# A change to a kernel

A Trainium2 kernel in Tile for eight cores. Each change is traced through the code before it is run; then its result is given, and at the end why.

## The reference

~~~python
import jax, jax.numpy as jnp
from jax import lax
import numpy as np
D_MODEL = 1024
BATCH = 1
SEQ = 2048
DEPTH = 1
CONV_WIDTH = D_MODEL
CONV_KERNEL = 31
HEAD_DIM = 64
N_Q_HEADS = 16
N_KV_HEADS = 4
GROUP = N_Q_HEADS // N_KV_HEADS
ATTN_WIDTH = N_Q_HEADS * HEAD_DIM
KV_WIDTH = N_KV_HEADS * HEAD_DIM
WINDOW = 128
BLOCK = 128
ROPE_THETA = 10000.0
RMS_EPS = 1e-5
LN_EPS = 1e-5
N_BRANCHES = 2
SECTION_WIDTHS = (
    2 * CONV_WIDTH,
    CONV_WIDTH,
    ATTN_WIDTH,
    KV_WIDTH,
    KV_WIDTH,
    ATTN_WIDTH,
    N_BRANCHES * D_MODEL,
)
SPLIT_POINTS = tuple(int(v) for v in np.cumsum(SECTION_WIDTHS)[:-1])
IN_WIDTH = sum(SECTION_WIDTHS)
kernel_name = "hybrid_conformer_conv_swa_sink_gated_block"
def rmsnorm(x, g):
    xf = x.astype(jnp.float32)
    y = xf * lax.rsqrt(jnp.mean(xf * xf, axis=-1, keepdims=True) + RMS_EPS)
    return (y * g.astype(jnp.float32)).astype(x.dtype)
def layernorm(x, g, b):
    xf = x.astype(jnp.float32)
    mu = jnp.mean(xf, axis=-1, keepdims=True)
    var = jnp.mean(jnp.square(xf - mu), axis=-1, keepdims=True)
    y = (xf - mu) * lax.rsqrt(var + LN_EPS)
    return (y * g.astype(jnp.float32) + b.astype(jnp.float32)).astype(x.dtype)
def rope(t, pos):
    inv_freq = ROPE_THETA ** (-jnp.arange(0, HEAD_DIM, 2, dtype=jnp.float32) / HEAD_DIM)
    ang = pos.astype(jnp.float32)[:, None] * inv_freq[None, :]
    cos = jnp.cos(ang)[None, :, None, :]
    sin = jnp.sin(ang)[None, :, None, :]
    tf = t.astype(jnp.float32)
    t1, t2 = jnp.split(tf, 2, axis=-1)
    out = jnp.concatenate([t1 * cos - t2 * sin, t2 * cos + t1 * sin], axis=-1)
    return out.astype(t.dtype)
def conformer_conv(glu_in, w_dw, b_dw, ln_g, ln_b):
    a, b = jnp.split(glu_in, 2, axis=-1)
    h = a * jax.nn.sigmoid(b)
    h = lax.conv_general_dilated(
        h, w_dw[:, None, :].astype(h.dtype), window_strides=(1,),
        padding=[(CONV_KERNEL - 1, 0)],
        dimension_numbers=("NWC", "WIO", "NWC"),
        feature_group_count=CONV_WIDTH) + b_dw
    h = layernorm(h, ln_g, ln_b)
    return jax.nn.silu(h)
def sliding_window_attention(q, k, v, sinks):
    B, S = q.shape[0], q.shape[1]
    nb = S // BLOCK
    qb = q.reshape(B, nb, BLOCK, N_KV_HEADS, GROUP, HEAD_DIM)
    def band(t):
        tb = t.reshape(B, nb, BLOCK, N_KV_HEADS, HEAD_DIM)
        prev = jnp.pad(tb, ((0, 0), (1, 0), (0, 0), (0, 0), (0, 0)))[:, :-1]
        return jnp.concatenate([prev, tb], axis=2)
    kb, vb = band(k), band(v)
    scores = jnp.einsum("bnqhgd,bnkhd->bnhgqk", qb, kb).astype(jnp.float32) * (HEAD_DIM ** -0.5)
    qi = jnp.arange(BLOCK)[:, None]
    kj = jnp.arange(2 * BLOCK)[None, :]
    rel = qi + BLOCK - kj
    in_window = (rel >= 0) & (rel < WINDOW)
    key_pos = jnp.arange(nb)[:, None, None] * BLOCK - BLOCK + kj[None]
    mask = in_window[None] & (key_pos >= 0)
    scores = jnp.where(mask[None, :, None, None], scores, jnp.float32(-1e30))
    sink = sinks.astype(jnp.float32).reshape(N_KV_HEADS, GROUP)[None, None, :, :, None, None]
    m = jnp.maximum(jnp.max(scores, axis=-1, keepdims=True), sink)
    p = jnp.exp(scores - m)
    denom = jnp.sum(p, axis=-1, keepdims=True) + jnp.exp(sink - m)
    probs = (p / denom).astype(v.dtype)
    out = jnp.einsum("bnhgqk,bnkhd->bnqhgd", probs, vb)
    return out.reshape(B, S, ATTN_WIDTH)
def setup_float32(seed: int = 0) -> dict:
    key = jax.random.key(0)
    ks = jax.random.split(key, 13)
    f32 = jnp.float32
    x = jax.random.normal(ks[0], (BATCH, SEQ, D_MODEL), f32)
    norm_g = 1.0 + 0.02 * jax.random.normal(ks[1], (DEPTH, D_MODEL), f32)
    w_in = jax.random.normal(ks[2], (DEPTH, D_MODEL, IN_WIDTH), f32) * D_MODEL ** -0.5
    conv_dw_w = jax.random.normal(ks[3], (DEPTH, CONV_KERNEL, CONV_WIDTH), f32) * CONV_KERNEL ** -0.5
    conv_dw_b = 0.02 * jax.random.normal(ks[4], (DEPTH, CONV_WIDTH), f32)
    conv_ln_g = 1.0 + 0.02 * jax.random.normal(ks[5], (DEPTH, CONV_WIDTH), f32)
    conv_ln_b = 0.02 * jax.random.normal(ks[6], (DEPTH, CONV_WIDTH), f32)
    w_conv_out = jax.random.normal(ks[7], (DEPTH, CONV_WIDTH, D_MODEL), f32) * CONV_WIDTH ** -0.5
    attn_sinks = 0.5 * jax.random.normal(ks[8], (DEPTH, N_Q_HEADS), f32)
    w_attn_out = jax.random.normal(ks[9], (DEPTH, ATTN_WIDTH, D_MODEL), f32) * ATTN_WIDTH ** -0.5
    w_out = jax.random.normal(ks[10], (DEPTH, D_MODEL, D_MODEL), f32) * D_MODEL ** -0.5
    final_norm_g = 1.0 + 0.02 * jax.random.normal(ks[11], (D_MODEL,), f32)
    return {"x": x, "norm_g": norm_g, "w_in": w_in, "conv_dw_w": conv_dw_w,
            "conv_dw_b": conv_dw_b, "conv_ln_g": conv_ln_g, "conv_ln_b": conv_ln_b,
            "w_conv_out": w_conv_out, "attn_sinks": attn_sinks, "w_attn_out": w_attn_out,
            "w_out": w_out, "final_norm_g": final_norm_g}
def reference_float32(x, norm_g, w_in, conv_dw_w, conv_dw_b, conv_ln_g, conv_ln_b,
              w_conv_out, attn_sinks, w_attn_out, w_out, final_norm_g):
    B, S = x.shape[0], x.shape[1]
    pos = jnp.arange(S, dtype=jnp.int32)
    for l in range(DEPTH):
        h = rmsnorm(x, norm_g[l])
        proj = jnp.einsum("bsd,de->bse", h, w_in[l])
        glu_in, conv_gate, q, k, v, attn_gate, merge_logits = jnp.split(proj, SPLIT_POINTS, axis=-1)
        c = conformer_conv(glu_in, conv_dw_w[l], conv_dw_b[l], conv_ln_g[l], conv_ln_b[l])
        y_conv = jnp.einsum("bsc,cd->bsd", c * jax.nn.silu(conv_gate), w_conv_out[l])
        q = rope(q.reshape(B, S, N_Q_HEADS, HEAD_DIM), pos)
        k = rope(k.reshape(B, S, N_KV_HEADS, HEAD_DIM), pos)
        v = v.reshape(B, S, N_KV_HEADS, HEAD_DIM)
        a = sliding_window_attention(q, k, v, attn_sinks[l])
        y_attn = jnp.einsum("bsa,ad->bsd", a * jax.nn.silu(attn_gate), w_attn_out[l])
        gates = jax.nn.sigmoid(merge_logits)
        g_conv, g_attn = jnp.split(gates, 2, axis=-1)
        merged = g_conv * y_conv + g_attn * y_attn
        x = x + jnp.einsum("bsd,de->bse", merged, w_out[l])
    return rmsnorm(x, final_norm_g)
_drawn_inputs = setup_float32
def setup_float32(seed=0):
    import zlib
    import numpy as np
    out = dict(_drawn_inputs(seed))
    spreads = {}
    factors = {'norm_g': 8.0,
     'conv_dw_b': 25.215,
     'conv_ln_g': 108.55,
     'conv_ln_b': 106.38,
     'attn_sinks': 200.0,
     'final_norm_g': 22.616}
    for name, (base, spread) in spreads.items():
        noise = np.random.default_rng([zlib.crc32(name.encode()), seed]).standard_normal(out[name].shape)
        drawn = base * np.exp(spread * noise) if base else spread * noise
        out[name] = __import__('jax').numpy.asarray(drawn.astype(out[name].dtype))
    for name, factor in factors.items():
        out[name] = (out[name] * factor).astype(out[name].dtype)
    return out
def setup_inputs():
    return {k: jnp.asarray(v).astype(jnp.bfloat16) for k, v in setup_float32(0).items()}
def reference(**inputs):
    out = reference_float32(**{k: v.astype(jnp.float32) for k, v in inputs.items()})
    return jax.tree.map(lambda v: v.astype(jnp.bfloat16), out)
~~~

## The kernel

This version passes the check below.

~~~python
import contextlib
import ml_dtypes
import numpy as np
import concourse.bass as bass
import concourse.tile as tile
from concourse import mybir
from concourse.libnrt import PhysicalAddress, logical_to_physical_core_id
from concourse.replica_groups import get_dma_mask_from_physical
BF = mybir.dt.bfloat16
F32 = mybir.dt.float32
U32 = mybir.dt.uint32
ACT = mybir.ActivationFunctionType
ALU = mybir.AluOpType
AX = mybir.AxisListType
P = 128
D = 1024
S = 2048
R = 256
KT = 8
HALO = 128
ROWS = R + HALO
GPAD = 292
HN = 286
C_GATE, C_Q, C_K, C_V, C_AG, C_MC, C_MA = 2048, 3072, 4096, 4352, 4608, 5632, 6656
def input_shard_spec():
    return {}
def _tables():
    pos = np.arange(S, dtype=np.float32)
    inv = (10000.0 ** (-np.arange(0, 64, 2, dtype=np.float32) / 64)).astype(np.float32)
    ang = pos[None, :] * inv[:, None]
    cos = np.tile(np.cos(ang), (4, 1)).astype(np.float32)
    sin = np.tile(np.sin(ang), (4, 1)).astype(np.float32)
    perm = np.zeros((P, P), np.float32)
    for m in range(P):
        if m % 64 < 32:
            perm[m + 32, m] = -1.0
        else:
            perm[m - 32, m] = 1.0
    ident = np.eye(P, dtype=np.float32)
    q = np.arange(P)[:, None]
    j = np.arange(P)[None, :]
    upper = (j > q).astype(np.float32)
    m32 = (np.arange(P)[:, None] % 32 == np.arange(32)[None, :]).astype(np.float32) * 0.5
    consts = np.concatenate([ident, perm, upper.T, m32], axis=1).astype(ml_dtypes.bfloat16)
    sel = np.stack([(np.arange(P)[:, None] % n) == (np.arange(P)[None, :] % n) for n in (64, 32)], axis=1).astype(np.float32) / D
    core = np.zeros((8, P, 2), np.float32)
    core[:7, :, 0] = 1.0
    core[0, :, 1] = -1e30
    return cos, sin, consts, upper, core, sel
def kernel(tc, ins, outs):
    nc = tc.nc
    V, A, G, PE = nc.vector, nc.scalar, nc.gpsimd, nc.tensor
    cos_np, sin_np, consts_np, upper_np, core_np, sel_np = _tables()
    consts_d = nc.inline_tensor(consts_np, name="consts_tab")
    cos_d = nc.inline_tensor(cos_np, name="cos_tab")
    sin_d = nc.inline_tensor(sin_np, name="sin_tab")
    upper_d = nc.inline_tensor(upper_np.astype(np.uint32), name="upper_tab")
    sel_d = nc.inline_tensor(sel_np, name="sel_tab")
    core_d = nc.inline_tensor(core_np, name="core_tab")
    x_d = ins["x"].rearrange("b s d -> (b s) d")
    w_in = ins["w_in"].rearrange("o (kt p) e -> p (o kt) e", p=P)
    out_d = outs[0].rearrange("b s d -> (b s) d")
    ET = mybir.EngineType
    with contextlib.ExitStack() as es:
        cpool = es.enter_context(tc.tile_pool(name="const", bufs=1))
        apool = es.enter_context(tc.tile_pool(name="act", bufs=1))
        tpool = es.enter_context(tc.tile_pool(name="tmp", bufs=2))
        wpool = es.enter_context(tc.tile_pool(name="w", bufs=7))
        ps = es.enter_context(tc.tile_pool(name="ps", bufs=4, space=bass.MemoryType.PSUM))
        ps2 = es.enter_context(tc.tile_pool(name="ps2", bufs=3, space=bass.MemoryType.PSUM))
        ps3 = es.enter_context(tc.tile_pool(name="ps3", bufs=1, space=bass.MemoryType.PSUM))
        dpool = es.enter_context(tc.tile_pool(name="dram", bufs=1, space=bass.MemoryType.DRAM))
        def psum(shape, dt=F32):
            return ps.tile(shape, dt, name="mm", tag="mm")
        def psum2(shape, dt=F32):
            return ps2.tile(shape, dt, name="at", tag="at")
        def psum3(shape, dt=F32):
            return ps3.tile(shape, dt, name="tp", tag="tp")
        def ftmp(n=R, dt=F32):
            return tpool.tile([P, n], dt, name="f", tag="f", bufs=6)
        order = ["b0", "a0", "b1", "a1", "kv", "q0", "q1", "g0", "mc0", "g1", "mc1", "c0", "ma0", "c1", "ma1",
                 "wa0", "wa1", "wc0", "wc1", "wo0", "wo1"]
        w_src = {"b0": 1024, "b1": 1536, "a0": 0, "a1": 512, "kv": C_K, "q0": C_Q, "q1": C_Q + 512, "g0": C_AG, "g1": C_AG + 512,
                 "c0": C_GATE, "c1": C_GATE + 512, "mc0": C_MC, "mc1": C_MC + 512, "ma0": C_MA, "ma1": C_MA + 512}
        w_out3 = {"wa": "w_attn_out", "wc": "w_conv_out", "wo": "w_out"}
        chunks = {}
        def load(nm, parts=1):
            t = wpool.tile([P, KT, 512], BF, name="wch", tag="wch")
            if nm in w_src:
                src = w_in[:, :, w_src[nm]:w_src[nm] + 512]
            else:
                src = ins[w_out3[nm[:2]]].rearrange("o (t p) e -> p (o t) e", p=P)[:, :, int(nm[2]) * 512:int(nm[2]) * 512 + 512]
            n = 512 // parts
            chunks[nm] = t
            return [lambda q=nc.sync, i=i: q.dma_start(out=t[:, :, i * n:(i + 1) * n], in_=src[:, :, i * n:(i + 1) * n])
                    for i in range(parts)]
        def load_next():
            for nm in order:
                if nm not in chunks:
                    load(nm)[0]()
                    return
        hT = apool.tile([P, KT, R], BF, name="hT")
        hg = apool.tile([P, KT, R + 4], BF, name="hg", tag="hg")
        hgt = apool.tile([P, KT, 32], BF, name="hgt")
        hgd = dpool.tile([D, GPAD], BF, name="hgd")
        kr = apool.tile([P, 2, ROWS], BF, name="kr")
        vt = apool.tile([P, 3, 256], BF, name="vt")
        def proj(out, nm, o, r0, n):
            w = chunks[nm]
            for k in range(KT):
                PE.matmul(out, lhsT=w[:, k, o:o + P], rhs=hT[:, k, r0:r0 + n], start=(k == 0), stop=(k == KT - 1))
        def glu_evac(i, pb, pa):
            tb = ftmp()
            A.activation(out=tb[:], in_=pb[:], func=ACT.Tanh, scale=0.5)
            V.scalar_tensor_tensor(out=hg[:, i, 0:R], in0=tb[:], scalar=1.0, in1=pa[:], op0=ALU.add, op1=ALU.mult)
        with tc.manual_schedule(engines={ET.PE, ET.SP, ET.DVE, ET.Activation, ET.Pool}):
            warm = cpool.tile([P, 512], BF, name="warm")
            V.memset(warm[:], 0.0)
            eps = cpool.tile([P, 1], F32, name="eps")
            V.memset(eps[:], 1e-5)
            wps = psum2([P, 512])
            def warmup(n):
                for _ in range(n):
                    PE.matmul(wps[:], lhsT=warm[:, 0:P], rhs=warm[:], start=True, stop=True)
            lb, la = load("b0", 2), load("a0", 2)
            cb = cpool.tile([P, 3 * P + 32], BF, name="cb")
            nc.scalar.dma_start(out=cb[:], in_=consts_d[:, :])
            ident, perm, upT, m32 = cb[:, 0:P], cb[:, P:2 * P], cb[:, 2 * P:3 * P], cb[:, 3 * P:]
            ngrow = cpool.tile([8, P], BF, name="ngrow")
            nc.scalar.dma_start(out=ngrow[:], in_=ins["norm_g"].rearrange("o (t p) -> (o t) p", p=P))
            dum = cpool.tile([P, 1], F32, name="dum")
            A.activation(out=dum[:], in_=eps[:], func=ACT.Sqrt)
            wt = apool.tile([P, D], BF, name="wt", tag="wt")
            V.memset(wt[:], 0.0)
            vrow = cpool.tile([24, P], BF, name="vrow")
            for i, nm in enumerate(["conv_dw_b", "conv_ln_g", "conv_ln_b"]):
                G.dma_start(out=vrow[8 * i:8 * i + 8, :], in_=ins[nm].rearrange("o (t p) -> (o t) p", p=P))
            dw = ins["conv_dw_w"].rearrange("o k c -> (o k) c")
            for s in range(4):
                n = 8 if s < 3 else 7
                G.dma_start(out=wt[32 * s:32 * s + n, :], in_=dw[s:s + 4 * (n - 1) + 1:4, :])
            G.memset(hg[:, :, R:R + 4], 0.0)
            halo = contextlib.ExitStack()
            hx = halo.enter_context(tc.collective(replica_groups=[list(range(8))], shared_outs=[hgd[:], kr[:], vt[:]],
                                                  sems=4, alternate_barrier_sems=True))
            pid = nc.sync.partition_id()
            own = pid * R
            xt = apool.tile([P, 2, D], BF, name="xt", tag="xt")
            core_t = cpool.tile([P, 2], F32, name="core_t")
            nc.sync.dma_start(out=xt[:, 0, :], in_=x_d[bass.ds(own, P), :])
            lb[0]()
            nc.sync.dma_start(out=xt[:, 1, :], in_=x_d[bass.ds(own + P, P), :])
            la[0]()
            nc.sync.dma_start(out=core_t[:], in_=core_d[bass.ds(pid, 1), :, :].rearrange("o p c -> p (o c)"))
            lb[1]()
            la[1]()
            for _ in range(3):
                load_next()
            ropet = cpool.tile([P, 2, R], F32, name="ropet")
            nc.sync.dma_start(out=ropet[:, 0, :], in_=cos_d[:, bass.ds(own, R)])
            nc.sync.dma_start(out=ropet[:, 1, :], in_=sin_d[:, bass.ds(own, R)])
            up_u = cpool.tile([P, P], U32, name="up_u")
            nc.sync.dma_start(out=up_u[:], in_=upper_d[:, :])
            skb = cpool.tile([P, 16], BF, name="skb")
            nc.sync.dma_start(out=skb[:], in_=ins["attn_sinks"].broadcast_to([P, 16]))
            load_next()
            xr = apool.tile([P, 3 * 512 + 2 * 256], BF, name="xr")
            fg = cpool.tile([P, 512 + 256], BF, name="fg")
            sel = cpool.tile([P, 2, P], F32, name="sel")
            ones = cpool.tile([P, P], BF, name="ones")
            V.memset(ones[:], 1.0 / 1024)
            warmup(13)
            gv = cpool.tile([P, 4, KT], F32, name="gv")
            ng, bdw, lng, lnb = gv[:, 0, :], gv[:, 1, :], gv[:, 2, :], gv[:, 3, :]
            vps = psum3([P, 8], BF)
            PE.transpose(vps[:], ngrow[:], ident[0:8, 0:8])
            ss = cpool.tile([P, 2], F32, name="ss")
            xns = {}
            def norm_a(j):
                junk = tpool.tile([P, D], BF, name="junk", tag="junk", bufs=1)
                A.activation(out=junk[:], in_=xt[:, j, :], func=ACT.Square, accum_out=ss[:, j:j + 1])
                sq = tpool.tile([P, 1], F32, name="sq", tag="sq")
                A.activation(out=sq[:], in_=ss[:, j:j + 1], func=ACT.Sqrt, scale=1.0 / D, bias=eps[:, 0:1])
                rs = tpool.tile([P, 1], F32, name="rs", tag="rs")
                V.reciprocal(out=rs[:], in_=sq[:])
                xn = tpool.tile([P, D], BF, name="xn", tag="xn")
                for hf in range(2):
                    cs = slice(hf * 512, hf * 512 + 512)
                    V.tensor_scalar(out=xn[:, cs], in0=xt[:, j, cs], scalar1=rs[:, 0:1], scalar2=None, op0=ALU.mult)
                xns[j] = xn
            def norm_b(j):
                tp = psum2([P, KT, P], BF)
                for k in range(KT):
                    PE.transpose(tp[:, k, :], xns[j][:, k * P:(k + 1) * P], ident)
                for hf in range(2):
                    ks = slice(hf * 4, hf * 4 + 4)
                    V.tensor_tensor(out=hT[:, ks, j * P:(j + 1) * P], in0=tp[:, ks, :],
                                    in1=ng[:, ks].unsqueeze(2).broadcast_to([P, 4, P]), op=ALU.mult)
            tiles = [(psum([P, R]), psum([P, R])) for _ in range(2)]
            def first(ab, i, r0, n):
                proj(tiles[i][ab][:, r0:r0 + n], ("b0", "a0")[ab], i * P, r0, n)
            def first2(ab, r0, n):
                w = chunks[("b0", "a0")[ab]]
                for k in range(KT):
                    for i in range(2):
                        PE.matmul(tiles[i][ab][:, r0:r0 + n], lhsT=w[:, k, i * P:i * P + P], rhs=hT[:, k, r0:r0 + n],
                                  start=(k == 0), stop=(k == KT - 1))
            norm_a(0)
            V.tensor_copy(out=ng, in_=vps[:])
            norm_b(0)
            norm_a(1)
            first2(0, 0, P)
            norm_b(1)
            first2(1, 0, P)
            first2(0, P, P)
            first(1, 0, P, P)
            first(1, 1, P, P)
            for i in range(2):
                glu_evac(i, *tiles[i])
            vps2 = psum3([P, 24], BF)
            PE.transpose(vps2[:], vrow[:], ident[0:24, 0:24])
            V.tensor_copy(out=gv[:, 1:4, :].rearrange("p a b -> p (a b)"), in_=vps2[:])
            wsh = apool.tile([P, 32, 32], BF, name="wsh", tag="wsh")
            V.transpose(out=wsh[:].rearrange("p g t -> p (g t)"), in_=wt[:])
            wc = apool.tile([P, 32, 8, 32], BF, name="wc", tag="wcb")
            def wc_part(eng, q):
                eng.tensor_tensor(out=wc[:, q * 4:q * 4 + 4],
                                  in0=wsh[:, q * 4:q * 4 + 4, 0:8].unsqueeze(3).broadcast_to([P, 4, 8, 32]),
                                  in1=m32.unsqueeze(1).unsqueeze(1).broadcast_to([P, 4, 8, 32]), op=ALU.mult)
            for q in range(6):
                wc_part(G, q)
        ms = es.enter_context(contextlib.ExitStack())
        ms.enter_context(tc.manual_schedule(engines={ET.PE, ET.SP}))
        hsh = apool.tile([P, 32, HN], BF, name="hsh", tag="hsh")
        def shift_wr(i0, n):
            nc.sync.dma_start(out=hgd[i0 * P:(i0 + n) * P, 32:GPAD].rearrange("(t p) c -> p t c", p=P), in_=hg[:, i0:i0 + n, :])
            V.tensor_scalar(out=hgt[:, i0:i0 + n, :], in0=hg[:, i0:i0 + n, R - 32:R], scalar1=core_t[:, 0:1], scalar2=None, op0=ALU.mult)
        def shift_rd(i0, n):
            for s in range(4):
                nc.sync.dma_start(out=hsh[32 * s:32 * s + 32, i0 * 4:(i0 + n) * 4, :],
                                  in_=hgd[i0 * P:(i0 + n) * P, s:s + HN].rearrange("(g c) t -> c g t", c=32))
        for i in range(2, 8):
            pb = psum([P, R])
            proj(pb[:], f"b{i // 4}", i % 4 * P, 0, R)
            pa = psum([P, R])
            proj(pa[:], f"a{i // 4}", i % 4 * P, 0, R)
            glu_evac(i, pb, pa)
            if i == 2:
                wc_part(V, 6)
            if i == 4:
                wc_part(V, 7)
            if i == 3:
                shift_wr(0, 4)
                load_next()
            if i == 7:
                shift_wr(4, 4)
        def exchange(q0, sends):
            incs = set()
            for arm in tc.SwitchCoreId([ET.Pool]):
                rank = arm.logical % 8
                base = arm.logical - rank
                phys = [logical_to_physical_core_id(base + r, arm.node_id_4, trn_type="TRN2") for r in range(8)]
                dst = PhysicalAddress.from_phys(phys[(rank + 1) % 8])
                mask = 0xffff
                for r in range(8):
                    mask &= get_dma_mask_from_physical(phys[r], phys[(r + 1) % 8])
                incs.add(bin(mask).count("1"))
                for q, pairs in enumerate(sends, q0):
                    hx.remote_dma_fused([bass.RemoteDMATransfer(
                        dma_engine_mask=mask, pieces=[
                            ([bass.Src(i_)], [bass.Dst(o_, rid=dst.rid, pnc=dst.pnc, write_sem=hx.sems[q].sem)])
                            for o_, i_ in pairs])])
            (n,) = incs
            for q, pairs in enumerate(sends, q0):
                hx.wait_inc(hx.sems[q], n, acquire=[o_ for o_, _ in pairs], expected_ns=6000 if q0 else None)
        exchange(0, [[(hgd[i * P:(i + 1) * P, 0:32], hgt[:, i, :]) for i in range(h, h + 4)] for h in (0, 4)])
        shift_rd(0, 4)
        shift_rd(4, 4)
        qr = apool.tile([P, 8, R], BF, name="qr", tag="wsh")
        kd = apool.tile([P, 2, ROWS], BF, name="kd", tag="wt")
        vd = apool.tile([P, 2, 256], BF, name="vd")
        def rope_a(pq, n):
            qb = tpool.tile([P, n], BF, name="qb", tag="qb")
            A.activation(out=qb[:], in_=pq, func=ACT.Copy)
            return qb
        def rope_b(dst, pq, qb, eng):
            n = R
            pr = psum2([P, n])
            PE.matmul(pr[:], lhsT=perm, rhs=qb[:], start=True, stop=True)
            t1, t2 = ftmp(n), ftmp(n)
            V.tensor_tensor(out=t1[:], in0=pq, in1=ropet[:, 0, :], op=ALU.mult)
            V.tensor_tensor(out=t2[:], in0=pr[:], in1=ropet[:, 1, :], op=ALU.mult)
            eng.tensor_tensor(out=dst, in0=t1[:], in1=t2[:], op=ALU.add)
        pend = []
        def flush():
            while pend:
                rope_b(*pend.pop(0))
        for kk in range(2):
            pk = psum([P, R])
            proj(pk[:], "kv", kk * P, 0, R)
            flush()
            pend.append((kr[:, kk, HALO:ROWS], pk[:], rope_a(pk[:], R), V))
        for j in range(2):
            pv = psum([P, 256])
            for k in range(KT):
                PE.matmul(pv[:], lhsT=hT[:, k, j * P:(j + 1) * P], rhs=chunks["kv"][:, k, 256:512], start=(k == 0), stop=(k == KT - 1))
            flush()
            A.activation(out=vt[:, j + 1, :], in_=pv[:], func=ACT.Copy, scale=2.0)
        exchange(2, [[(kr[:, kk, 0:HALO], kr[:, kk, R:ROWS]) for kk in range(2)], [(vt[:, 0, :], vt[:, 2, :])]])
        halo.close()
        for _ in range(5):
            load_next()
        for hh in range(8):
            pq = psum([P, R])
            proj(pq[:], f"q{hh // 4}", hh % 4 * P, 0, R)
            flush()
            pend.append((qr[:, hh, :], pq[:], rope_a(pq[:], R), G))
            if hh % 4 == 3:
                load_next()
        for kk in range(2):
            A.activation(out=kd[64:128, kk, :], in_=kr[0:64, kk, :], func=ACT.Copy)
            V.tensor_copy(out=kd[0:64, kk, :], in_=kr[64:128, kk, :])
        G.tensor_tensor(out=vd[:], in0=vt[:, 0:2, :], in1=vt[:, 1:3, :], op=ALU.subtract)
        sk = cpool.tile([P, 16], F32, name="sk")
        V.tensor_copy(out=sk[:].rearrange("p (g h t) -> p g h t", g=4, h=2), in_=skb[:].rearrange("p (g t h) -> p g h t", g=4, h=2))
        nsk = cpool.tile([P, 16], F32, name="nsk")
        V.tensor_scalar(out=nsk[:], in0=sk[:], scalar1=-1.0, scalar2=None, op0=ALU.mult)
        hgb = cpool.tile([P, 2, KT], F32, name="hgb")
        V.tensor_scalar(out=hgb[:], in0=gv[:, 2:4, :], scalar1=0.5, scalar2=None, op0=ALU.mult)
        sgc = apool.tile([P, KT, R], BF, name="sgc")
        sga = apool.tile([P, KT, R], BF, name="sga")
        oT = apool.tile([P, KT, R], BF, name="oT")
        def gate(dst, nm, i):
            pg = psum([P, R])
            proj(pg[:], f"{nm}{i // 4}", i % 4 * P, 0, R)
            flush()
            tg_ = ftmp()
            A.activation(out=tg_[:], in_=pg[:], func=ACT.Tanh, scale=0.5)
            V.scalar_tensor_tensor(out=dst, in0=tg_[:], scalar=1.0, in1=pg[:], op0=ALU.add, op1=ALU.mult)
            if i % 4 == 3:
                load_next()
        for r_, n, nq, xo_, fo in ((0, 64, 1, 0, 0), (P, 64, 2, 512, None), (64, 32, 2, 1536, 512)):
            w = n * 8
            for j in range(P // n):
                nc.sync.dma_start(out=xr[n * j:n * j + n, xo_:xo_ + nq * w].rearrange("r (q c) -> r q c", c=w),
                                  in_=x_d[bass.ds(own + r_, nq * n), j * w:j * w + w].rearrange("(q r) c -> r q c", r=n))
                if fo is not None:
                    nc.sync.dma_start(out=fg[n * j:n * j + n, fo:fo + w],
                                      in_=ins["final_norm_g"].rearrange("(o d) -> o d", o=1)[:, j * w:j * w + w].broadcast_to([n, w]))
        nc.sync.dma_start(out=sel[:], in_=sel_d[:, :, :])
        def hi(off, fn, *args):
            with tc.high_priority(offset=off):
                return fn(*args)
        def attn_a(rt, g):
            sts = [psum2([P, 2, 256]), psum2([P, 2, 256])]
            for t in range(2):
                for half in range(2):
                    lo = 64 * half
                    PE.matmul(sts[half][:, t, :], lhsT=qr[lo:lo + 64, 2 * g + t, rt * P:(rt + 1) * P],
                              rhs=(kr if g % 2 == half else kd)[lo:lo + 64, g // 2, rt * P:rt * P + 256], start=True, stop=True,
                              skip_group_check=True)
            mx = tpool.tile([P, 4], F32, name="mx", tag="mx")
            for half in range(2):
                st = sts[half]
                if rt == 0:
                    V.tensor_scalar(out=st[:, :, 0:P], in0=st[:, :, 0:P], scalar1=core_t[:, 1:2], scalar2=None, op0=ALU.add)
                V.copy_predicated(out=st[:, :, P:256], mask=up_u[:].unsqueeze(1).broadcast_to([P, 2, P]), data=st[:, :, 0:P])
                V.tensor_reduce(out=mx[:, half * 2:half * 2 + 2], in_=st[:, :, P:256], axis=AX.X, op=ALU.max)
            nb = tpool.tile([P, 4], F32, name="nb", tag="nb")
            V.scalar_tensor_tensor(out=nb[:], in0=mx[:], scalar=-0.125, in1=nsk[:, g * 4:g * 4 + 4], op0=ALU.mult, op1=ALU.min)
            esk = tpool.tile([P, 4], F32, name="esk", tag="esk")
            V.tensor_tensor(out=esk[:], in0=sk[:, g * 4:g * 4 + 4], in1=nb[:], op=ALU.add)
            pb = tpool.tile([P, 4, P], BF, name="pb", tag="pb")
            dn = tpool.tile([P, 4], F32, name="dn", tag="dn")
            for half in range(2):
                for t in range(2):
                    c = half * 2 + t
                    A.activation(out=pb[:, c, :], in_=sts[half][:, t, P:256], func=ACT.Exp, scale=0.125,
                                 bias=nb[:, c:c + 1], accum_out=dn[:, c:c + 1])
            A.activation(out=esk[:], in_=esk[:], func=ACT.Exp)
            V.tensor_tensor(out=dn[:], in0=dn[:], in1=esk[:], op=ALU.add)
            V.reciprocal(out=dn[:], in_=dn[:])
            pn = tpool.tile([P, 4, P], BF, name="pn", tag="pn")
            for c in range(4):
                V.tensor_scalar(out=pn[:, c, :], in0=pb[:, c, :], scalar1=dn[:, c:c + 1], scalar2=None, op0=ALU.mult)
            return pn
        def attn_b(pn):
            tp = psum3([P, 4, P], BF)
            for h in range(4):
                PE.transpose(tp[:, h, :], pn[:, h, :], ident)
            pp = tpool.tile([P, 4, P], BF, name="pp", tag="pp")
            pc = tpool.tile([P, 4, P], BF, name="pc", tag="pc")
            V.tensor_tensor(out=pp[:], in0=tp[:], in1=upT.unsqueeze(1).broadcast_to([P, 4, P]), op=ALU.mult)
            A.activation(out=pc[:], in_=tp[:], func=ACT.Copy)
            return pp, pc
        def attn_c(rt, g, pp, pc):
            po = psum3([P, 2, P])
            for half in range(2):
                lo = half * 64
                PE.matmul(po[lo:lo + 64, :, :], lhsT=vd[:, rt, g * 64:g * 64 + 64], rhs=pp[:, 2 * half:2 * half + 2, :], start=True, stop=False)
            for half in range(2):
                lo = half * 64
                PE.matmul(po[lo:lo + 64, :, :], lhsT=vt[:, rt + 1, g * 64:g * 64 + 64], rhs=pc[:, 2 * half:2 * half + 2, :], start=False, stop=True)
            V.tensor_tensor(out=oT[:, g * 2:g * 2 + 2, rt * P:(rt + 1) * P], in0=po[:],
                            in1=sga[:, g * 2:g * 2 + 2, rt * P:(rt + 1) * P], op=ALU.mult)
        cv = apool.tile([P, KT, R], BF, name="cv", tag="xt")
        cq = apool.tile([P, KT, R], BF, name="cq", tag="cq")
        mg = apool.tile([P, 2, KT, R], BF, name="mg")
        cT = apool.tile([P, KT, R], BF, name="cT", tag="hg")
        mu = cpool.tile([P, R], F32, name="mu")
        var = cpool.tile([P, R], F32, name="var")
        def conv(i):
            pc = psum([P, R])
            for tg in range(8):
                for j in range(4):
                    g = 4 * i + j
                    PE.matmul(pc[32 * j:32 * j + 32, :], lhsT=wc[:, g, tg, :],
                              rhs=hsh[:, g, 2 + 4 * tg:2 + 4 * tg + R], start=(tg == 0), stop=(tg == 7))
            A.activation(out=cv[:, i, :], in_=pc[:], func=ACT.Identity, bias=bdw[:, i:i + 1])
            G.tensor_tensor(out=cq[:, i, :], in0=cv[:, i, :], in1=cv[:, i, :], op=ALU.mult)
        def stats():
            pm = psum([P, R])
            for i in range(KT):
                PE.matmul(pm[:], lhsT=ones[:], rhs=cv[:, i, :], start=(i == 0), stop=(i == KT - 1))
            pe2 = psum([P, R])
            for i in range(KT):
                PE.matmul(pe2[:], lhsT=ones[:], rhs=cq[:, i, :], start=(i == 0), stop=(i == KT - 1))
            A.activation(out=mu[:], in_=pm[:], func=ACT.Copy)
            V.tensor_tensor(out=var[:], in0=mu[:], in1=mu[:], op=ALU.mult)
            V.tensor_tensor(out=var[:], in0=pe2[:], in1=var[:], op=ALU.subtract)
            V.tensor_scalar(out=var[:], in0=var[:], scalar1=0.0, scalar2=1e-5, op0=ALU.max, op1=ALU.add)
            A.activation(out=var[:], in_=var[:], func=ACT.Ln)
            A.activation(out=var[:], in_=var[:], func=ACT.Exp, scale=-0.5)
        big = apool.tile([P, KT, R], F32, name="big")
        lnc = apool.tile([P, KT, R], F32, name="lnc", tag="lnc")
        def ln_a(i):
            G.tensor_tensor(out=big[:, i, :], in0=cv[:, i, :], in1=mu[:], op=ALU.subtract)
            G.tensor_tensor(out=big[:, i, :], in0=big[:, i, :], in1=var[:], op=ALU.mult)
            G.tensor_scalar(out=lnc[:, i, :], in0=big[:, i, :], scalar1=lng[:, i:i + 1], scalar2=lnb[:, i:i + 1], op0=ALU.mult, op1=ALU.add)
        def ln_b(i):
            e = big[:, i, :]
            th = ftmp()
            A.activation(out=th[:], in_=e, func=ACT.Tanh, scale=hgb[:, 0, i:i + 1], bias=hgb[:, 1, i:i + 1])
            u = tpool.tile([P, R], BF, name="u", tag="u")
            V.scalar_tensor_tensor(out=u[:], in0=th[:], scalar=1.0, in1=lnc[:, i, :], op0=ALU.add, op1=ALU.mult)
            V.tensor_tensor(out=cT[:, i, :], in0=u[:], in1=sgc[:, i, :], op=ALU.mult)
        def mgate(b, i):
            pg = psum([P, R])
            proj(pg[:], f"{('mc', 'ma')[b]}{i // 4}", i % 4 * P, 0, R)
            A.activation(out=mg[:, b, i, :], in_=pg[:], func=ACT.Tanh, scale=0.5)
            if i % 4 == 3:
                load_next()
        fillers = []
        for i in range(8):
            fillers += [lambda i=i: gate(sga[:, i, :], "g", i), lambda i=i: mgate(0, i)]
        for i in range(8):
            fillers += [lambda i=i: (gate(sgc[:, i, :], "c", i), ln_b(i)), lambda i=i: mgate(1, i)]
        fillers += [lambda i=i: (y_attn(i, slice(P, R)), y_attn(i + 1, slice(P, R))) for i in (0, 2, 4, 6)]
        def fill(n):
            for _ in range(n):
                if fillers:
                    fillers.pop(0)()
        mT = apool.tile([P, KT, R], BF, name="mT", tag="cq")
        y2 = apool.tile([P, KT, R], F32, name="y2", tag="lnc")
        def y_attn(i, rs_):
            o = (i % 4) * P
            n = rs_.stop - rs_.start
            pz = (psum, psum2)[i % 2 if n == 64 else 0]([P, n])
            for k in range(KT):
                PE.matmul(pz[:], lhsT=chunks[f"wa{i // 4}"][:, k, o:o + P], rhs=oT[:, k, rs_], start=(k == 0), stop=(k == KT - 1))
            V.scalar_tensor_tensor(out=y2[:, i, rs_], in0=mg[:, 1, i, rs_], scalar=1.0, in1=pz[:], op0=ALU.add, op1=ALU.mult)
        def y_conv(i, rs_):
            o = (i % 4) * P
            n = rs_.stop - rs_.start
            py = (psum, psum2)[i % 2]([P, n])
            for k in range(KT):
                PE.matmul(py[:], lhsT=chunks[f"wc{i // 4}"][:, k, o:o + P], rhs=cT[:, k, rs_], start=(k == 0), stop=(k == KT - 1))
            y1 = ftmp(n)
            V.scalar_tensor_tensor(out=y1[:], in0=mg[:, 0, i, rs_], scalar=1.0, in1=py[:], op0=ALU.add, op1=ALU.mult)
            V.tensor_tensor(out=mT[:, i, rs_], in0=y1[:], in1=y2[:, i, rs_], op=ALU.add)
        for i in range(8):
            conv(i)
            flush()
            if i == 3:
                A.activation(out=dum[:], in_=cv[:, 3, 0:1], func=ACT.Ln, scale=0.0, bias=1.0)
        steps = [(rt, g) for rt in (1, 0) for g in range(4)]
        pns, pvs = {}, {}
        for n in range(10):
            if n < 8:
                pns[n] = hi(400, attn_a, *steps[n])
            if n == 0:
                fill(1)
                hi(1000, stats)
                for i in range(KT):
                    ln_a(i)
                fill(2)
                continue
            fill(1)
            if n >= 2:
                hi(800, attn_c, *steps[n - 2], *pvs[n - 2])
            fill(2 if n < 9 else 0)
            if n < 9:
                pvs[n - 1] = hi(800, attn_b, pns[n - 1])
                fill(1)
        fill(len(fillers))
        recvs = [apool.tile([P, 8, D], BF, name="recv0", tag="hsh"), apool.tile([P, 8, D], BF, name="recv1", tag="wcb")]
        pieces = [(128, 64, 512, 0), (192, 64, 1024, 0), (0, 64, 0, 0), (64, 32, 1536, 512), (96, 32, 1792, 512)]
        mines = []
        def final_a(q):
            r0, n, xo_, fo = pieces[q]
            nt, w = P // n, n * 8
            po = psum([P, w])
            for k in range(KT):
                for j in range(nt):
                    c0 = j * w
                    PE.matmul(po[n * j:n * j + n, :], lhsT=mT[:, k, r0:r0 + n],
                              rhs=chunks[f"wo{c0 // 512}"][:, k, c0 % 512:c0 % 512 + w], start=(k == 0), stop=(k == KT - 1))
            xo = tpool.tile([P, w], F32, name="xo", tag="xo")
            nh = w // 256
            s2 = tpool.tile([P, 2], F32, name="s2", tag="s2")
            for c in range(nh):
                cs = slice(c * 256, c * 256 + 256)
                V.scalar_tensor_tensor(out=xo[:, cs], in0=po[:, cs], scalar=0.125, in1=xr[:, xo_ + c * 256:xo_ + c * 256 + 256],
                                       op0=ALU.mult, op1=ALU.add)
                jk = tpool.tile([P, 256], BF, name="jk", tag="jk")
                A.activation(out=jk[:], in_=xo[:, cs], func=ACT.Square, accum_out=s2[:, c:c + 1])
            if nh == 2:
                V.tensor_tensor(out=s2[:, 0:1], in0=s2[:, 0:1], in1=s2[:, 1:2], op=ALU.add)
            return xo, s2
        def final_b(q, xo, s2):
            r0, n, xo_, fo = pieces[q]
            w = n * 8
            pt = psum3([P, 1])
            PE.matmul(pt[:], lhsT=sel[:, 0 if n == 64 else 1, :], rhs=s2[:, 0:1], start=True, stop=True)
            rs = tpool.tile([P, 1], F32, name="rsf", tag="rsf")
            A.activation(out=rs[:], in_=pt[:], func=ACT.Sqrt, bias=eps[:, 0:1])
            V.reciprocal(out=rs[:], in_=rs[:])
            mine = apool.tile([P, w], BF, name=f"mine{q}")
            V.scalar_tensor_tensor(out=mine[:], in0=xo[:], scalar=rs[:, 0:1], in1=fg[:, fo:fo + w], op0=ALU.mult, op1=ALU.mult)
            mines.append(mine)
        def own_out(q, eng):
            r0, n, _, _ = pieces[q]
            w = n * 8
            for j in range(P // n):
                eng.dma_start(out=out_d[r0:r0 + n, j * w:j * w + w], in_=mines[q][n * j:n * j + n, :])
        pend2 = []
        def settle():
            while pend2:
                final_b(*pend2.pop(0))
        for q in range(4):
            rs_ = slice((q * 64 + P) % R, (q * 64 + P) % R + 64)
            for i in range(KT):
                if q >= 2:
                    y_attn(i, rs_)
                if q >= 2 and i == 5:
                    settle()
            for i in range(KT):
                y_conv(i, rs_)
                if i == 5:
                    settle()
            settle()
            pend2.append((q,) + final_a(q))
            if q == 3:
                pend2.append((4,) + final_a(4))
            if q:
                own_out(q - 1, A)
        settle()
        ms.close()
        es.enter_context(tc.manual_schedule(engines={ET.PE, ET.SP, ET.Activation, ET.Pool}))
        np_ = len(pieces)
        def slot(q, lo, hi_):
            r0, n, _, _ = pieces[q]
            return recvs[r0 // P][r0 % P:r0 % P + n, lo:hi_, :]
        with tc.collective(replica_groups=[list(range(8))], shared_outs=[r[:] for r in recvs], sems=np_, alternate_barrier_sems=True) as cc:
            for arm in tc.SwitchCoreId([ET.Pool]):
                rank = arm.logical % 8
                base = arm.logical - rank
                phys = [logical_to_physical_core_id(base + r, arm.node_id_4, trn_type="TRN2") for r in range(8)]
                dst = PhysicalAddress.from_phys(phys[0])
                masks = [get_dma_mask_from_physical(phys[r], phys[0]) for r in range(8)]
                if rank == 0:
                    cc.wait_entry_barrier(synchronizes=[recvs[0][:]])
                    n = sum(bin(m).count("1") for m in masks[1:])
                    for q in range(np_):
                        cc.wait_inc(cc.sems[q], n * P // pieces[q][1], acquire=[slot(q, 0, 8)])
                else:
                    for q in range(np_):
                        r0, n, _, _ = pieces[q]
                        w = n * 8
                        for j in range(P // n):
                            cc.remote_dma(recvs[r0 // P][r0 % P:r0 % P + n, rank, j * w:j * w + w], mines[q][n * j:n * j + n, :],
                                          remote_sem=cc.sems[q], pid=dst.pnc, routing_id=dst.rid, dma_engine_mask=masks[rank])
        own_out(3, A)
        own_out(4, G)
        with tc.If(pid == 0):
            for q, (r0, n, _, _) in enumerate(pieces):
                nc.sync.dma_start(out=out_d.rearrange("(k r) d -> r k d", k=8)[r0:r0 + n, 1:8, :], in_=slot(q, 1, 8))
~~~

## The check

Each version is built for the chip and then run in the instruction-level simulator with its race detector on. The run must end, and the outputs must be finite and agree with the reference within bounds. A version can fail by a data race, a semaphore race, a deadlock, NaN or inf, wrong values, a read of memory that it has not written, or a refusal by the build. The simulator fills memory that was never written with NaN and refuses most reads of bytes that still belong to an earlier tile. Tile gives a tile its slot at its first write; tiles of one tag take their slots in the order in which the code first writes them, while other ready work may be reordered; a deadlock over slots is found when the kernel is built. The race detector takes semaphore waits and drains, with what follows from them, as order. Queue order serves between TensorE's matmuls and transposes, except in the row-tile case below; on another engine it does not order a compute instruction's write after an earlier compute instruction's read, whatever the distance. It also counts as data races, when nothing orders them, two engines on one PSUM bank and 32-partition quadrant, reads included; two matmuls from different row tiles of one tiling mode into one bank and quadrant; and two Pool instructions in which different Q7 cores both read or both write the same 16 partitions, the cores being counted from each operand's start partition. A wait on an engine's compute instruction covers its earlier compute instructions. Most reads of SBUF or PSUM bytes last written under another tensor's name are refused, padding included.

## Change 1, to the kernel above

~~~diff
--- before.py
+++ after.py
@@ -321,6 +321,9 @@
             A.activation(out=kd[64:128, kk, :], in_=kr[0:64, kk, :], func=ACT.Copy)
             V.tensor_copy(out=kd[0:64, kk, :], in_=kr[64:128, kk, :])
         G.tensor_tensor(out=vd[:], in0=vt[:, 0:2, :], in1=vt[:, 1:3, :], op=ALU.subtract)
+        cbias = cpool.tile([1, 2 * P], BF, name="cbias")
+        V.memset(cbias[:], 1.0)
+        V.tensor_scalar(out=cbias[:, P:2 * P], in0=cbias[:, P:2 * P], scalar1=core_t[0:1, 1:2], scalar2=None, op0=ALU.mult)
         sk = cpool.tile([P, 16], F32, name="sk")
         V.tensor_copy(out=sk[:].rearrange("p (g h t) -> p g h t", g=4, h=2), in_=skb[:].rearrange("p (g t h) -> p g h t", g=4, h=2))
         nsk = cpool.tile([P, 16], F32, name="nsk")
@@ -357,13 +360,15 @@
                 for half in range(2):
                     lo = 64 * half
                     PE.matmul(sts[half][:, t, :], lhsT=qr[lo:lo + 64, 2 * g + t, rt * P:(rt + 1) * P],
-                              rhs=(kr if g % 2 == half else kd)[lo:lo + 64, g // 2, rt * P:rt * P + 256], start=True, stop=True,
+                              rhs=(kr if g % 2 == half else kd)[lo:lo + 64, g // 2, rt * P:rt * P + 256], start=True, stop=(rt == 1),
                               skip_group_check=True)
+                if rt == 0:
+                    for half in range(2):
+                        PE.matmul(sts[half][:, t, 0:P], lhsT=cbias[:, 0:P], rhs=cbias[:, P:2 * P], start=False, stop=True,
+                                  skip_group_check=True)
             mx = tpool.tile([P, 4], F32, name="mx", tag="mx")
             for half in range(2):
                 st = sts[half]
-                if rt == 0:
-                    V.tensor_scalar(out=st[:, :, 0:P], in0=st[:, :, 0:P], scalar1=core_t[:, 1:2], scalar2=None, op0=ALU.add)
                 V.copy_predicated(out=st[:, :, P:256], mask=up_u[:].unsqueeze(1).broadcast_to([P, 2, P]), data=st[:, :, 0:P])
                 V.tensor_reduce(out=mx[:, half * 2:half * 2 + 2], in_=st[:, :, P:256], axis=AX.X, op=ALU.max)
             nb = tpool.tile([P, 4], F32, name="nb", tag="nb")
@@ -419,12 +424,10 @@
             A.activation(out=cv[:, i, :], in_=pc[:], func=ACT.Identity, bias=bdw[:, i:i + 1])
             G.tensor_tensor(out=cq[:, i, :], in0=cv[:, i, :], in1=cv[:, i, :], op=ALU.mult)
         def stats():
-            pm = psum([P, R])
-            for i in range(KT):
-                PE.matmul(pm[:], lhsT=ones[:], rhs=cv[:, i, :], start=(i == 0), stop=(i == KT - 1))
-            pe2 = psum([P, R])
-            for i in range(KT):
-                PE.matmul(pe2[:], lhsT=ones[:], rhs=cq[:, i, :], start=(i == 0), stop=(i == KT - 1))
+            pm, pe2 = psum([P, R]), psum([P, R])
+            for dst, src, ks in ((pe2, cq, range(7)), (pm, cv, range(8)), (pe2, cq, (7,))):
+                for i in ks:
+                    PE.matmul(dst[:], lhsT=ones[:], rhs=src[:, i, :], start=(i == 0), stop=(i == KT - 1))
             A.activation(out=mu[:], in_=pm[:], func=ACT.Copy)
             V.tensor_tensor(out=var[:], in0=mu[:], in1=mu[:], op=ALU.mult)
             V.tensor_tensor(out=var[:], in0=pe2[:], in1=var[:], op=ALU.subtract)
@@ -483,17 +486,20 @@
             flush()
             if i == 3:
                 A.activation(out=dum[:], in_=cv[:, 3, 0:1], func=ACT.Ln, scale=0.0, bias=1.0)
+        ms.close()
         steps = [(rt, g) for rt in (1, 0) for g in range(4)]
         pns, pvs = {}, {}
+        with tc.manual_schedule(engines={ET.PE, ET.SP, ET.Activation}):
+            stats()
+            pns[0] = hi(400, attn_a, *steps[0])
+        ms.enter_context(tc.manual_schedule(engines={ET.PE, ET.SP}))
         for n in range(10):
-            if n < 8:
+            if 0 < n < 8:
                 pns[n] = hi(400, attn_a, *steps[n])
             if n == 0:
-                fill(1)
-                hi(1000, stats)
                 for i in range(KT):
                     ln_a(i)
-                fill(2)
+                fill(3)
                 continue
             fill(1)
             if n >= 2:
~~~

### Trace

1. Hunks in order.
 - Hunk 1 adds `cbias`, a [1, 256] bf16 tile in `cpool`, written by a DVE memset and by a DVE `tensor_scalar` reading `core_t[0:1, 1:2]`.
 - Hunk 2, in `attn_a`: the score matmuls get `stop=(rt == 1)`. For `rt == 0`, two K=1 matmuls per `t` add into `sts[half][:, t, 0:P]` (tag `at`). The DVE add of `core_t[:, 1:2]` goes.
 - Hunk 3, in `stats`: `pm` and `pe2` (tag `mm`) are both taken at the top, and the PE order becomes cq 0-6, cv 0-7, cq 7.
 - Hunk 4: `ms` is closed, `stats` and the first `attn_a` are traced with Activation also in manual order, `ms` is entered again, and the first trip loses `fill(1)` and `stats` and gains `fill(3)`.

2. Who writes `cbias` before PE reads it? `V.memset(cbias[:], 1.0)` covers all 256 columns of partition 0. The scaling then rewrites columns 128-255 in place. Both go through one tile, so Tile's RAW tracking puts a semaphore between them; DVE is automatically scheduled here, but dependencies still bind. The scalar is [1, 1] fp32 at partition 0, the same start partition as the data, so the operands are legal and no different-quadrant pair arises. `core_t` was loaded by an SP DMA long before, under that name. Growth is 512 bytes per partition, so no space sum is due. Closed by the memset covering the whole tile.

3. Values. `core[0, :, 1] = -1e30`, and 0 elsewhere. On core 0 columns 128-255 become bf16 of -1e30, which is finite since bf16 has the fp32 exponent range; on other cores they are 0. The product with `cbias[:, 0:P]` = 1.0 is a [128, 128] block of about -1e30, or of 0. The deleted line added the same to columns 0-127 of each `t`. Rounding of -1e30 does not matter: exp of 0.125 times it is 0. The column range matches `st[:, :, 0:P]`.

4. Does the bias accumulate, or is it lost to has-written bits? `[P, 2, 256]` fp32 is 2048 bytes, one whole bank per half. For rt=0:
 - t=0: half 0 writes columns 0-255 of bank X with start, half 1 the same in bank Y. The bits of columns 0-255 are set. Bias to X columns 0-127 with `start=False` adds, then bias to Y.
 - t=1: `start=True` on X clears the bits of the whole bank, not the data, and writes columns 256-511. The t=0 block is already complete, so its cleared bits do no harm. Bias to columns 256-383 finds its bits set and adds. Bank Y likewise.
 The Trainium skill's PSUM page states this clearing rule, over bank and quadrants written. M is 128 in all of them, so all four quadrants take part. Had both biases come after both t values, the t=0 bias would have overwritten; the indentation puts the block inside `for t`. Closed by `if rt == 0:` sitting under the t loop.

5. Group flags. For rt=0 the score matmul has stop False, and t=1 in the same bank opens with start after the bias had `stop=True`. All of these matmuls carry `skip_group_check=True`, so the checker does not refuse the pairing. `stop` has no effect on the bits.

6. Row tiles. Half 1 has its operands at partitions 64-127 and writes bank Y; the bias to Y has its operands at partition 0. Is this two row tiles in one bank and quadrant? The score matmuls have K=64, a 64-row tile at row 0 or row 64. The bias has K=1, which does not occupy a 64-row tile: the array divides into 32-row strips, so one row fits a 32-row tile at row 0. The race rule is for different row tiles of one tiling mode. The PE sequence for one t is: 64-row tile 0 to X, 64-row tile 64 to Y, small tile 0 to X, small tile 0 to Y. Within 64-row mode, in one `attn_a` call X is written only from row 0 and Y only from row 64. Within the small mode, both come from row 0. Within one `attn_a` call no same-mode pair shares a bank from two rows. Across modes the remaining order is PE queue order, and matmuls start and complete in program order by the Trainium skill's TensorE page. The builder's choice of tile size for K=1 is not printed; only a 64-row choice would make the bank Y pair a race. This closes by the printed rule, with a residue of doubt.

7. What went with the removed DVE add? It was the first DVE touch of `st` for rt=0; now `copy_predicated` is the first. It writes `st[:, :, P:256]` and reads `st[:, :, 0:P]`, the range the bias writes last, so Tile makes it wait for the bias matmuls. For rt=1 the path is unchanged apart from scheduling. `core_t` is still used in `shift_wr`.

8. `stats` by hand. `pe2` takes the first `mm` slot with cq 0 and start True, adds cq 1-6, leaves its group open while `pm` runs cv 0 (start) to cv 7 (stop) in another slot, then adds cq 7 with stop. Each `mm` tile has its own bank, so `pm`'s start does not clear `pe2`'s bits. Each group has one start and one stop. `pm` is named first but first written second; slots follow first writes, and the PE order is fixed, so nothing crosses. There are 4 slots: the conv tiles release through their Identity evacuation, which does not depend on `stats`. `mu` reads `pm` after cv 7, and `var` reads `pe2` after cq 7.

9. Does the new Activation order form a cycle? The A order in the scope is: `mu` copy, Ln on `var`, Exp on `var`, four attention Exps, Exp on `esk`. The PE order is the 16 `stats` matmuls, then 4 score matmuls. `mu` needs cv 7, which needs the earlier A evacuation of conv 7; that precedes in trace and waits only for PE. Ln needs DVE work that needs `mu` and `pe2`. The attention Exps need `nb`, which comes from DVE after the scores; nothing in `stats` needs the attention. The `at` tag has 3 slots, and two are taken. No backward edge appears.

10. The scopes. `ms` is an ExitStack; after `close()` it can take a new context, and it does before the loop, so the later `ms.close()` still has something to close. PE and SP are manual on all three pieces, and no instruction is traced between them. Moving an engine between manual and automatic order already occurs in both directions in the surrounding code, at the end of the first scope and at the final section.

11. Loop trips. n=0 runs `ln_a` for 8 indices after `var` exists in trace order, then `fill(3)`, the same number as 1 plus 2. n=1 calls `attn_a` step 1 and later `attn_b(pns[0])`; `pns[0]` was set before the loop. n=7 is the last `attn_a`; n=8 and 9 drain. `ln_b` is only in fillers from index 16 on, after `ln_a`. `sga` gates 0 and 1 are written in the first three fillers; the first `attn_c`, at n=2, needs blocks 0 and 1. By then `fill(1)`, `fill(2)`, `fill(1)` and `fill(1)` have brought the count to 8, so gates 0-3 are traced.

12. Weighing. Values, bits, banks, slots and orders close. The riskiest new access is the K=1 bias into bank Y after a matmul from rows 64-127; it closes because the K=64 and K=1 matmuls belong to different tiling modes, while inside one `attn_a` call a bank has a single row tile within each mode. The forecast is a pass, with a PE row-tile race as the main alternative.

Verdict before the run: it passes the check (chance of passing: 72 in 100).

### Result

The version passed the check.

## Why change 1 passed

A near version gave wrong values:

~~~text
AssertionError: relative error 4.462944e-02 > 2e-2
assert 0.044629435246809804 < 0.02
~~~

From that version to this one:

~~~diff
--- before.py
+++ after.py
@@ -322,7 +322,7 @@
             V.tensor_copy(out=kd[0:64, kk, :], in_=kr[64:128, kk, :])
         G.tensor_tensor(out=vd[:], in0=vt[:, 0:2, :], in1=vt[:, 1:3, :], op=ALU.subtract)
-        cbias = cpool.tile([1, 3 * P], BF, name="cbias")
+        cbias = cpool.tile([1, 2 * P], BF, name="cbias")
         V.memset(cbias[:], 1.0)
-        V.tensor_scalar(out=cbias[:, P:3 * P], in0=cbias[:, P:3 * P], scalar1=core_t[0:1, 1:2], scalar2=None, op0=ALU.mult)
+        V.tensor_scalar(out=cbias[:, P:2 * P], in0=cbias[:, P:2 * P], scalar1=core_t[0:1, 1:2], scalar2=None, op0=ALU.mult)
         sk = cpool.tile([P, 16], F32, name="sk")
         V.tensor_copy(out=sk[:].rearrange("p (g h t) -> p g h t", g=4, h=2), in_=skb[:].rearrange("p (g t h) -> p g h t", g=4, h=2))
@@ -363,8 +363,8 @@
                               rhs=(kr if g % 2 == half else kd)[lo:lo + 64, g // 2, rt * P:rt * P + 256], start=True, stop=(rt == 1),
                               skip_group_check=True)
-            if rt == 0:
-                for half in range(2):
-                    PE.matmul(sts[half][:, :, 0:P], lhsT=cbias[:, 0:P], rhs=cbias[:, P:3 * P], start=False, stop=True,
-                              skip_group_check=True)
+                if rt == 0:
+                    for half in range(2):
+                        PE.matmul(sts[half][:, t, 0:P], lhsT=cbias[:, 0:P], rhs=cbias[:, P:2 * P], start=False, stop=True,
+                                  skip_group_check=True)
             mx = tpool.tile([P, 4], F32, name="mx", tag="mx")
             for half in range(2):
@@ -487,9 +487,13 @@
             if i == 3:
                 A.activation(out=dum[:], in_=cv[:, 3, 0:1], func=ACT.Ln, scale=0.0, bias=1.0)
-        hi(1000, stats)
+        ms.close()
         steps = [(rt, g) for rt in (1, 0) for g in range(4)]
         pns, pvs = {}, {}
+        with tc.manual_schedule(engines={ET.PE, ET.SP, ET.Activation}):
+            stats()
+            pns[0] = hi(400, attn_a, *steps[0])
+        ms.enter_context(tc.manual_schedule(engines={ET.PE, ET.SP}))
         for n in range(10):
-            if n < 8:
+            if 0 < n < 8:
                 pns[n] = hi(400, attn_a, *steps[n])
             if n == 0:
~~~

`sts[half]` is `[P, 2, 256]` fp32: 2048 bytes, one whole PSUM bank holding both `t` values. The rule is on the Trainium skill's PSUM page: a matmul with `start=True` clears the written-bits, not the data, over the entire bank in the quadrants it writes. A matmul without it adds where the bit is set and overwrites where it is clear.

Here the bias stands inside `for t in range(2)`. For `t` = 0 it follows the score matmul that set the bits of columns 0-255, so it adds to columns 0-127. The `t` = 1 score matmul then clears those bits, but the finished sums stay. Its own bias finds columns 256-383 set.

In the near version `if rt == 0:` stood after the `t` loop and wrote `sts[half][:, :, 0:P]` in one matmul. By then the `t` = 1 start had cleared the bits of `t` = 0. The bias therefore replaced the `t` = 0 previous-block scores with 0 on cores 1 to 7. On core 0 it replaced them with about -1e30, which is harmless there. Finite but wrong scores in row tile 0 agree with `relative error 4.462944e-02 > 2e-2`; the message names no line, so this tie is by the rule. The last hunk of the diff moves `stats` and the first `attn_a` and fixes Activation's order; it changes no operand, and Tile keeps the dependencies in either order.

On a chip. No chip run of this version is shown, and a pass in the simulator leaves that open.

The trace in hindsight. The forecast was right. Step 4 decided it: it placed the bias before the next bank-wide clear, and said that with both biases after both `t` values "the t=0 bias would have overwritten", which is the near version's fault. No step that the forecast rests on is false. Step 1 is incomplete: the first trip's `fill(2)` goes too, as step 11 counts with "1 plus 2".

Step 6 and the closing of step 12 rest on a guess, that a K=1 operand forms a 32-row tile; the builder's choice is not printed. The pass settles that the detector reports no row-tile race into bank Y, though not which tile size was used. It also bears out steps 9 and 10 on Activation order and on re-entering `ms`.

To carry over. When a PSUM add moves from VectorE to an accumulating matmul and several regions share a bank, check that no other `start=True` into that bank and quadrant falls between each region's own start and its accumulate.
